# A change to a kernel

A Trainium2 kernel in raw Bass. Each change is traced through the code before it is run; then its result is given, and at the end why.

## The inputs

From the reference program:

~~~python
D_MODEL = 1024
BATCH = 1
SEQ = 256
DEPTH = 1
CHUNK = 64
N_META = 16
Q_BLOCK = 128
ROPE_THETA = 10000.0
NORM_EPS = 1e-6
NEG_INF = -1e30
FOX_HEADS = 8
FOX_HEAD_DIM = 64
DSA_HEADS = 8
Q_RANK = 256
KV_RANK = 128
QK_NOPE_DIM = 64
QK_ROPE_DIM = 32
V_HEAD_DIM = 64
IDX_HEADS = 4
IDX_HEAD_DIM = 64
IDX_ROPE_DIM = 32
IDX_TOPK_MAX = 256
N_EXPERTS = 32
TOP_K = 4
D_EXPERT = D_MODEL
SWIGLU_ALPHA = 1.702
SWIGLU_LIMIT = 7.0
EXPERT_BLOCK = 128
FOX_WIDTH = FOX_HEADS * FOX_HEAD_DIM
DSA_WIDTH = DSA_HEADS * V_HEAD_DIM
IN_SPLITS = (FOX_WIDTH, FOX_WIDTH, FOX_WIDTH, FOX_HEADS, Q_RANK, KV_RANK, QK_ROPE_DIM, IDX_HEAD_DIM, IDX_HEADS, D_MODEL, D_MODEL)
D_IN = sum(IN_SPLITS)
kernel_name = 'hybrid_fox_dsa_moe_meta_layer'
_drawn_inputs = setup_inputs
def setup_inputs(seed: int = 0) -> dict:
    key = jax.random.key(seed)
    ks = jax.random.split(key, 24)
    f32 = jnp.float32
    L = DEPTH
    def nrm(k, shape, scale):
        return jax.random.normal(k, shape, f32) * scale
    def gain(k, shape):
        return 1.0 + 0.02 * jax.random.normal(k, shape, f32)
    return {
        'x': nrm(ks[0], (BATCH, SEQ, D_MODEL), 1.0),
        'meta_tokens': nrm(ks[1], (N_META, D_MODEL), 1.0),
        'norm_mix_g': gain(ks[2], (L, D_MODEL)),
        'w_in': nrm(ks[3], (L, D_MODEL, D_IN), D_MODEL ** -0.5),
        'b_forget': nrm(ks[4], (L, FOX_HEADS), 0.1),
        'q_norm_g': gain(ks[5], (L, Q_RANK)),
        'w_uq': nrm(ks[6], (L, Q_RANK, DSA_HEADS * (QK_NOPE_DIM + QK_ROPE_DIM)), Q_RANK ** -0.5),
        'kv_norm_g': gain(ks[7], (L, KV_RANK)),
        'w_uk': nrm(ks[8], (L, DSA_HEADS, QK_NOPE_DIM, KV_RANK), KV_RANK ** -0.5),
        'w_uv': nrm(ks[9], (L, DSA_HEADS, KV_RANK, V_HEAD_DIM), KV_RANK ** -0.5),
        'w_qidx': nrm(ks[10], (L, Q_RANK, IDX_HEADS * IDX_HEAD_DIM), Q_RANK ** -0.5),
        'kidx_ln_g': gain(ks[11], (L, IDX_HEAD_DIM)),
        'kidx_ln_b': nrm(ks[12], (L, IDX_HEAD_DIM), 0.02),
        'w_branch_a': nrm(ks[13], (L, FOX_WIDTH, D_MODEL), FOX_WIDTH ** -0.5),
        'w_branch_b': nrm(ks[14], (L, DSA_WIDTH, D_MODEL), DSA_WIDTH ** -0.5),
        'w_out': nrm(ks[15], (L, D_MODEL, D_MODEL), D_MODEL ** -0.5),
        'norm_ffn_g': gain(ks[16], (L, D_MODEL)),
        'w_router': nrm(ks[17], (L, D_MODEL, N_EXPERTS), D_MODEL ** -0.5),
        'b_router': nrm(ks[18], (L, N_EXPERTS), 0.01),
        'w_gate_up': nrm(ks[19], (L, N_EXPERTS, D_MODEL, 2 * D_EXPERT), D_MODEL ** -0.5),
        'b_gate_up': nrm(ks[20], (L, N_EXPERTS, 2 * D_EXPERT), 0.01),
        'w_down': nrm(ks[21], (L, N_EXPERTS, D_EXPERT, D_MODEL), D_EXPERT ** -0.5),
        'b_down': nrm(ks[22], (L, N_EXPERTS, D_MODEL), 0.01),
        'norm_final_g': gain(ks[23], (D_MODEL,)),
    }
def setup_inputs(seed=0):
    import zlib
    import numpy as np
    out = dict(_drawn_inputs(seed))
    spreads = {}
    factors = {'kv_norm_g': 3.241, 'b_gate_up': 8.0, 'b_down': 8.0, 'norm_final_g': 2.904}
    for name, (base, spread) in spreads.items():
        noise = np.random.default_rng([zlib.crc32(name.encode()), seed]).standard_normal(out[name].shape)
        drawn = base * np.exp(spread * noise) if base else spread * noise
        out[name] = jnp.asarray(drawn.astype(out[name].dtype))
    for name, factor in factors.items():
        out[name] = (out[name] * factor).astype(out[name].dtype)
    return out
~~~

## The kernel

This version passes the check below. Parts that the changes do not touch are left out, as marked.

~~~python
import concourse.bass as bass
from concourse import mybir
from contextlib import ExitStack
P = 128
D = 1024
SEQ = 256
META = 16
KEYS = META + SEQ
CH = D // P
HEADS = 8
HD = 64
NOPE, ROPE = 64, 32
# ... lines 13 to 16 left out
EXPERTS, TOPK = 32, 4
ARENA = 32352
CAP = 64
PAIRS = EXPERTS // 2
RCOLS = EXPERTS + 2
# ... lines 22 to 24 left out
TAKEN = -3e38
C_QA, C_KA, C_VA, C_MID = 0, 512, 1024, 1536
MID = 8 + QRANK + KVRANK + ROPE + ID + IH
# ... lines 28 to 33 left out
K_ID, K_LT, K_ONE, K_FM, K_CM, K_IOTA, K_COS, K_SIN = 0, 128, 256, 384, 656, 928, 992, 1040
K_THR = 1088
KCOLS = 1092
SLOT = 2048
NSLOT = 8
MIX_LOADS = 24
GU_ROWS = 4
DN_ROWS = 2 * GU_ROWS
EWIDTH = GU_ROWS * 2 * D
ESLOT = 2 * NSLOT * SLOT // EWIDTH
GU_LOADS = CH // GU_ROWS
EXPERT_LOADS = GU_LOADS + 1
PASS_LOADS = EXPERTS * EXPERT_LOADS
PASS_USES = PASS_LOADS // ESLOT
QUARTERS = 4
QWIDTH = EWIDTH // QUARTERS
UNROLL = 2
TURN_LOADS = 2 * UNROLL * EXPERT_LOADS
TURN_USES = TURN_LOADS // ESLOT
TURNS = PAIRS // UNROLL
KEPT_TURN = 5
PIECE = 512
KEPT_FROM = (1, 2)
KEPT_PIECES = [(GU_ROWS - j) * 2 * D // PIECE for j in KEPT_FROM]
KEPT_BASE = (KEPT_PIECES[1], 0)
# ... lines 59 to 65 stand in the diff
BIAS_TURN = KEPT_TURN + 1
LAST_READ = [("mid", 2)] * 2 + [("ka", 1), ("ka", 3), ("qa", 1), ("qa", 3)] + [("va", 2)] * 2 \
    + [("gate", 2 * m + 1) for m in range(8)] + [("ba", 3)] * 2 + [("bb", 3)] * 2 \
# ... lines 69 to 71 left out
def mixer_jobs():
# ... lines 73 to 99 left out
    jobs += [("hT", 0, 0), ("hT", 0, 1), ("hT", 1, 0), ("hT", 1, 1)]
    return jobs
# ... lines 102 to 108 stand in the diff
          norm_final_g, consts, out):
    f32, i32 = mybir.dt.float32, mybir.dt.int32
# ... lines 111 to 116 stand in the diff
        def sb(name, cols, dt=f32):
            return ctx.enter_context(nc.sbuf_tensor(name, [P, cols], dt))
        def sem(name):
            return ctx.enter_context(nc.semaphore(name))
# ... lines 121 to 124 left out
        biasT = sb("biasT", 16 * EXPERTS)
        wr = sb("wr", CH * EXPERTS)
        bfor = sb("bfor", HEADS)
        brt = sb("brt", EXPERTS)
        st = sb("st", 64)
        rk = sb("rk", 8 * EXPERTS)
        gates = sb("gates", 2 * EXPERTS)
# ... lines 132 to 136 left out
        at = [0]
        def take(n):
            at[0] += n
            assert at[0] <= ARENA, at[0]
# ... lines 141 to 166 left out
        at[0] = tail = 15936
# ... lines 168 to 180 left out
        assert at[0] - tail >= NSLOT * SLOT
        more = arena[:, tail:tail + NSLOT * SLOT]
# ... lines 183 to 193 left out
        gain = pr[0:GU_LOADS, 0:GU_ROWS * P]
# ... lines 195 to 201 left out
        at[0] = 0
        hs = take(2 * D).rearrange("p (t n) -> p t n", t=2)
# ... lines 204 to 210 stand in the diff
            take(PIECE)
        small = at[0]
# ... lines 213 to 216 left out
        gz = take(2 * EXPERTS).rearrange("p (t e) -> p t e", t=2)
# ... lines 218 to 222 left out
        at_merged = min(n for n, a in enumerate(kept_at) if a >= merged_end)
        assert at[0] <= tail and kept_at[at_freed] <= freed and kept_at[at_freed + 1] < merged_end
        assert at_merged >= KEPT_BASE[0]
        bdn = arena[0:EXPERTS, kept_at[at_merged]:kept_at[at_merged] + D]
        pickgT = wr[:]
        fold = rk[:, 160:192]
        parts = [biasT[:, t * P:(t + 1) * P] for t in range(2)]
# ... lines 230 to 235 stand in the diff
        gfin = more[:, 3 * D:4 * D]
        ident = kst[:, K_ID:K_ID + P]
# ... lines 238 to 245 left out
        psum = ctx.enter_context(nc.psum_tensor("psum", [P, 8 * 512], f32))
        bank = [psum[:, n * 512:(n + 1) * 512] for n in range(8)]
        def banks(a, b):
            return psum[:, a * 512:b * 512]
        s_x = [sem(f"x_tile{t}_loaded") for t in range(3)]
# ... lines 251 to 255 left out
        s_bias = sem("biases_loaded")
        s_mixw = sem("small_mixer_weights_loaded")
        s_btf = sem("biases_transposed")
        s_bT = sem("biases_in_sbuf")
        s_late = sem("late_vectors_loaded")
        s_wr = sem("router_loaded")
        s_gfin = sem("final_gain_loaded")
# ... lines 263 to 270 stand in the diff
                          for n in range(ESLOT) for q in range(QUARTERS - 1)}
        s_eighth = sem("first_eighth_of_first_slot_used")
        s_seventh = sem("seventh_eighth_of_last_load_loaded")
        filled = [sem(f"bank{n}_filled") for n in range(ROT)]
        emptied = [sem(f"bank{n}_emptied") for n in range(ROT)]
# ... lines 276 to 310 left out
        s_rp = sem("router_partial_sums_ready")
        s_rc = sem("router_partial_sums_in_sbuf")
# ... lines 313 to 320 stand in the diff
        s_mask = sem("router_mask_ready")
        s_np = sem("pass_count_ready")
# ... lines 323 to 339 left out
        s_low = sem("features_of_even_expert_out_of_psum")
# ... lines 341 to 358 left out
        def job_bank(name):
            return bank[JOB[name] % ROT]
        def fill_begin(pe, name):
            n = JOB[name]
            if n >= ROT:
                pe.wait_ge(emptied[n % ROT], n // ROT)
        def fill_end(last, name):
            last.then_inc(filled[JOB[name] % ROT], 1)
        def wait_filled(eng, name):
            eng.wait_ge(filled[JOB[name] % ROT], JOB[name] // ROT + 1)
        def empty_end(last, name):
            last.then_inc(emptied[JOB[name] % ROT], 1)
        def wait_emptied(eng, name):
            eng.wait_ge(emptied[JOB[name] % ROT], JOB[name] // ROT + 1)
        def slot_done(eng, tb, o):
            idx = GU_LOADS + o
            eng.wait_ge(wide_used[idx % ESLOT], tb * (QUARTERS * TURN_USES) + QUARTERS * (idx // ESLOT + 1))
        def cols(first, n):
            return slice(first, first + n) if isinstance(first, int) else bass.ds(first, n)
        def strided(row, c, j):
            return row.rearrange("q (b p j) -> q b j p", p=P, j=j)[:, c // j, c % j, :]
        def slot(n):
            return ring[:, (n % NSLOT) * SLOT:(n % NSLOT + 1) * SLOT]
        def eslot(k):
            home, n = divmod(k % ESLOT, ESLOT // 2)
            return (ring if home else more)[:, n * EWIDTH:(n + 1) * EWIDTH]
# ... lines 385 to 398 left out
        def _(sp):
            sp.dma_start(h1[:, 0:D], x[0, 0:P, :]).then_inc(s_x[0], 16)
            sp.dma_start(kst[:, 0:P], consts[:, 0:P]).then_inc(s_idn, 16)
            first = slot(0)[:, 0:CH * (MID // 2)].rearrange("p (c n) -> p c n", c=CH)
            half = CH // 2
            sp.dma_start(first[:, 0:half, :], w_in_v[:, 0:half, C_MID:C_MID + MID // 2]).then_inc(s_first, 16)
            sp.dma_start(h1[:, D:2 * D], x[0, P:2 * P, :]).then_inc(s_x[1], 16)
            sp.dma_start(first[:, half:CH, :], w_in_v[:, half:CH, C_MID:C_MID + MID // 2]).then_inc(slot_loaded[0], 16)
# ... lines 407 to 424 left out
            def gate_up_rows(e, part):
                r = part * GU_ROWS * P
                return w_gu[0, cols(e, 1), r:r + GU_ROWS * P, :].rearrange("e (p j) n -> p (e j n)", j=GU_ROWS)
            def down_rows(e):
                return w_dn[0, cols(e, 1), :, :].rearrange("e (p j) n -> p (e j n)", j=DN_ROWS)
            def rows_of(idx_less, e0):
                m, part = divmod(idx_less, EXPERT_LOADS)
                return gate_up_rows(e0 + m, part) if part < GU_LOADS else down_rows(e0 + m - 1)
            def slot_free(idx, base):
                sp.wait_ge(wide_used[idx % ESLOT], base + QUARTERS * (idx // ESLOT))
            def part_of(idx, rows, q0, q1, arrived):
                part = slice(q0 * QWIDTH, q1 * QWIDTH)
                sp.dma_start(eslot(idx)[:, part], rows[:, part]).then_inc(arrived, 16)
            def whole_load(idx, base, e0):
# ... lines 439 to 447 stand in the diff
                            sp.wait_ge(s_eighth, passes + 1)
# ... lines 449 to 460 stand in the diff
                    whole = wide_loaded[idx % ESLOT]
                    slot_free(idx, base)
                    rows = rows_of(idx - GU_LOADS, 1) if left else down_rows(EXPERTS - 1)
                    if left >= HALVES:
                        part_of(idx, rows, 0, QUARTERS, whole)
                    elif left >= ESLOT:
                        part_of(idx, rows, 0, 2, half_loaded[left])
                        part_of(idx, rows, 2, QUARTERS, whole)
                    elif left:
                        for q in range(QUARTERS):
                            part_of(idx, rows, q, q + 1, whole if q == QUARTERS - 1 else quarter_loaded[left, q])
                    else:
                        for q in range(QUARTERS - 1):
                            part_of(idx, rows, q, q + 1, quarter_loaded[left, q])
                        sp.dma_start(eslot(idx)[:, 6 * D:7 * D], rows[:, 6 * D:7 * D]).then_inc(s_seventh, 16)
                        sp.dma_start(eslot(idx)[:, 7 * D:8 * D], rows[:, 7 * D:8 * D]).then_inc(whole, 16)
            def loops_of_loads(b, base, first, last):
                with sp.Fori(first, last) as j:
                    turn = j * (QUARTERS * TURN_USES) + base
                    if not isinstance(b, int):
                        turn = sp.snap(turn)
                    for o in range(TURN_LOADS):
                        whole_load(REFILL_END + o, turn, j * (2 * UNROLL) + 1)
            def whole_pass(b):
                base = b * (QUARTERS * PASS_USES)
                if not isinstance(b, int):
                    base = sp.snap(base)
                first_refill(base, b)
                kept_turn = (KEPT_LOAD[0] - REFILL_END) // TURN_LOADS
                assert (KEPT_LOAD[1] - REFILL_END) // TURN_LOADS == kept_turn
                loops_of_loads(b, base, 0, kept_turn)
                for idx in range(REFILL_END + kept_turn * TURN_LOADS, REFILL_END + (kept_turn + 1) * TURN_LOADS):
                    if idx in KEPT_LOAD:
                        slot_free(idx, base)
                        part_of(idx, rows_of(idx - GU_LOADS, 1), 0, KEPT_FROM[KEPT_LOAD.index(idx)],
                                wide_loaded[idx % ESLOT])
                        continue
                    whole_load(idx, base, 1)
                    if idx == KEPT_LOAD[0] + ESLOT:
                        sp.dma_start(bdn, b_dn[0]).then_inc(s_bdn, 16)
                loops_of_loads(b, base, kept_turn + 1, LOAD_TURNS)
                last_loads(base)
            def mixer_slots_free(first, last):
                for n in range(first, last):
                    job = LAST_READ[MIX_LOADS - NSLOT + n]
                    if job is None:
# ... lines 507 to 509 left out
            def last_slot_ahead():
                rows = gate_up_rows(1, 1)
                part_of(3, rows, 0, 2, s_ahead)
                yield
                part_of(3, rows, 2, 3, s_ahead)
# ... lines 515 to 527 stand in the diff
            sp.dma_start(eslot(2), gate_up_rows(1, 0)).then_inc(wide_loaded[2], 16)
            sp.wait_ge(s_mg, 4)
            kept_pieces(at_merged, sum(KEPT_PIECES), 0)
            ahead = last_slot_ahead()
            mixer_slots_free(4, 6)
            next(ahead)
            sp.wait_ge(s_three, 1)
            next(ahead)
            mixer_slots_free(7, 8)
# ... lines 537 to 554 stand in the diff
                    for n in range(at_freed, at_merged):
                        kept_pieces(n, n + 1, 0)
                    whole_pass(b)
            sp.wait_ge(wide_used[0], n_pass * (QUARTERS * PASS_USES))
            sp.dma_start(gfin, norm_final_g.rearrange("(a n) -> a n", a=1).broadcast_to([P, D])).then_inc(s_gfin, 16)
            for n, col in enumerate(OUT_COLS):
# ... lines 561 to 564 left out
        def _(pool):
# ... lines 566 to 580 left out
            pool.dma_start(wr[:].rearrange("p (b n) -> p b n", b=GU_LOADS),
                           w_router[0].rearrange("(b p j) e -> p b (j e)", p=P, j=GU_ROWS)).then_inc(s_wr, 16)
# ... lines 583 to 591 left out
        def _(sc):
            vector_rows(sc, norm_mix_g, V_MIX, CH, s_vec)
            sc.dma_start(gain,
                         norm_ffn_g.rearrange("a (c n) -> (a c) n", c=GU_LOADS)).then_inc(s_vec, 16)
            sc.wait_ge(s_clear, 1)
            sc.activation(st[:, 60:61], st[:, 61:62], ACT.Sqrt)
            for t, (rows, _) in enumerate(TILES):
# ... lines 599 to 603 left out
            def copy_out(name, dst, src):
                wait_filled(sc, name)
                empty_end(sc.activation(dst, src, ACT.Copy), name)
# ... lines 607 to 683 left out
            def output_tile(n):
                sc.wait_ge(s_pv, 2 * n + 2)
                dst = (oaT if n < 2 else obT)[:, 2 * (n % 2):2 * (n % 2) + 2, :]
                sc.activation(dst, bank[6 + n % 2].rearrange("p (c k) -> p c k", c=2), ACT.Copy).then_inc(s_on, 1)
            for i, (b, t, h) in enumerate(ITEMS):
# ... lines 689 to 704 left out
            for t in range(2):
# ... lines 706 to 712 left out
                sc.activation(hs[:, t, :].rearrange("q (b j p) -> q b j p", p=P, j=GU_ROWS),
                              h1[:, t * D:(t + 1) * D].rearrange("q (b p j) -> q b j p", p=P, j=GU_ROWS),
                              ACT.Copy, scale=st[:, 22 + t:23 + t]).then_inc(s_hs, 1)
            for t in range(2):
# ... lines 717 to 722 stand in the diff
                slot_done(sc, tb, o)
                if read is not None:
                    sc.wait_ge(s_act, read)
                sc.activation(gl.rearrange("q (b j p) -> q b j p", p=P, j=DN_ROWS),
                              banks(home, home + 2).rearrange("q (b p j) -> q b j p", p=P, j=DN_ROWS),
                              ACT.Copy).then_inc(s_gl, 1)
# ... lines 729 to 731 left out
            def pick_out(x, home, dst=pickgT):
                sc.wait_ge(s_pgf, x + 1)
                sc.activation(dst[0:CAP, :], bank[home][0:CAP, 0:2 * P], ACT.Copy)
                sc.activation(dst[CAP:2 * CAP, :], bank[home][0:CAP, 0:2 * P], ACT.Copy).then_inc(s_pgt, 1)
            def down_out(tb, o, home):
                slot_done(sc, tb, o)
                sc.activation(yr, bank[home], ACT.Copy).then_inc(s_y, 1)
            def expert_pair(tb, u, last):
# ... lines 740 to 751 left out
                rows_out(tb, o + 4, 2, a + 2)
                pick_out(a + 1, 7)
# ... lines 754 to 767 stand in the diff
                    for u in range(UNROLL):
                        expert_pair(tb, u, False)
                sc.wait_ge(s_gzf, b + 1)
                sc.activation(gT, bank[1][0:EXPERTS, 0:2 * P], ACT.Copy).then_inc(s_gT, 1)
                with sc.Fori(BIAS_TURN, TURNS - 1) as j:
                    tb = sc.snap(b * TURNS + j)
                    for u in range(UNROLL):
                        expert_pair(tb, u, False)
                tb = sc.snap(b * TURNS + (TURNS - 1))
# ... lines 777 to 779 left out
            for t in range(2):
                sc.wait_ge(s_acc[t], n_pass * EXPERTS)
# ... lines 782 to 788 left out
            for n, col in enumerate(OUT_COLS):
                sc.activation(fin[:, 1, col], fin[:, 1, col], ACT.Copy, scale=st[:, 31:32]).then_inc(s_fin1, 1)
# ... lines 791 to 793 left out
        def _(dve):
            v = nc.vector
            chain = [0]
            def link(ins):
                chain[0] += 1
                ins.then_inc(s_dch, 1)
                dve.wait_ge(s_dch, chain[0])
            def scaled(dst, src, vec, cols):
                return v.tensor_tensor(dst, src, vec.unsqueeze(2).broadcast_to([P] + cols), ALU.mult)
            def rope4(dst1, dst2, x1, x2, c, s, tmp):
# ... lines 804 to 807 left out
                link(v.tensor_tensor(d_, x2, c, ALU.mult))
                v.tensor_tensor(dst1, a, b_, ALU.subtract)
                return v.tensor_tensor(dst2, c_, d_, ALU.add)
            def input_scale(t):
# ... lines 812 to 819 left out
                link(ins)
# ... lines 821 to 832 left out
            def scaled_features(t):
# ... lines 834 to 836 left out
                v.tensor_tensor(xnT[:, :, col:col + rows], xr[:, :, t * P:(t + 1) * P],
                                bank[7 - t][:, 0:P].unsqueeze(1).broadcast_to([P, CH, P]), ALU.mult).then_inc(s_xn, 1)
# ... lines 839 to 890 left out
            v.tensor_tensor(lte, ltri, ident, ALU.add).then_inc(s_lte, 1)
# ... lines 892 to 924 left out
            for t in range(2):
                w = WIDTH[t]
                for h in range(IH):
                    n = t * IH + h
                    wait_emptied(dve, ("dots", t, h))
                    base = cmask[:, KEYS - w:KEYS] if h == 0 else isc[:, t, 0:w]
# ... lines 931 to 941 left out
            for i in range(len(ITEMS) + 2):
# ... lines 943 to 950 left out
                    ins = v.tensor_tensor_reduce(out=sm[:, i % 3, 0:w], in0=job_bank(("S", i))[:, 0:w],
                                                 in1=mask, scale=-scale, scalar=3e38, op0=ALU.add,
                                                 op1=ALU.min, accum_out=st[:, 16 + i % 3:17 + i % 3])
# ... lines 954 to 963 left out
                if i >= 2:
                    k = i - 2
                    _, t, h = ITEMS[k]
# ... lines 967 to 1004 left out
            def gathered_first(n):
                dve.wait_ge(s_gath, n * 2 + 1)
                for k in range(2):
                    scaled(xg[:, 2 * k:2 * k + 2, :], bank[0][:, 256 * k:256 * (k + 1)].rearrange("p (c j) -> p c j", c=2),
                           vT[:, V_FFN + 2 * k:V_FFN + 2 * k + 2], [2, P]).then_inc(s_xg if k else s_xg0, 1)
            def gathered(n, first=0):
                for k in range(first, 2):
                    dve.wait_ge(s_gath, n * 2 + (k + 1))
                    scaled(xg[:, 4 * k:4 * k + 4, :], bank[k].rearrange("p (c j) -> p c j", c=4),
# ... lines 1014 to 1023 left out
            def features_out(t, n):
                name = ("hT", t, n)
                wait_filled(dve, name)
                src = job_bank(name).rearrange("p (c k) -> p c k", c=4)
                empty_end(scaled(hT[:, 4 * n:4 * n + 4, t * P:(t + 1) * P], src,
# ... lines 1029 to 1036 left out
            def partial_sums_out(t):
                dve.wait_ge(s_rp, t + 1)
                v.tensor_copy(parts[t], bank[7 - t][:, 256:256 + P]).then_inc(s_rc, 1)
            def choose(t):
                dve.wait_ge(s_rt, t + 1)
                link(v.scalar_tensor_tensor(lg[:, t, :], bank[7 - t][:, 0:EXPERTS], st[:, 22 + t:23 + t],
                                            brt[:], ALU.mult, ALU.add))
                link(v.max(st[:, 40:48], lg[:, t, :]))
                link(v.match_replace(wk[:, 32 * t:32 * t + 32], st[:, 36:44], lg[:, t, :], TAKEN))
# ... lines 1046 to 1049 left out
            def rank_tile(t):
                dve.wait_ge(s_rank, t + 1)
                v.scalar_tensor_tensor(rk3[:, t, 0:EXPERTS], bank[7][:, 64 + 32 * t:96 + 32 * t], RANK0,
                                       msk[:, 32 * t:32 * t + 32], ALU.add, ALU.mult).then_inc(s_rkt, 1)
                dve.wait_ge(s_rkt, t + 1)
# ... lines 1055 to 1062 stand in the diff
            add_projected(1, 0)
            features_out(0, 1)
            row_scale(0)
# ... lines 1066 to 1069 left out
            rank_tile(0)
            features_out(1, 1)
            row_scale(1)
# ... lines 1073 to 1079 stand in the diff
            v.tensor_copy(npi[:], st[:, 49:50]).then_inc(s_np, 1)
            dve.wait_ge(s_np, 1)
            n_pass = dve.value_load(npi[0:1, 0:1], min_val=1, max_val=SEQ // CAP)
            bias = biasT[:].rearrange("p (m e) -> p m e", e=EXPERTS)
            STEPS, FIRST_STEPS = 3, 1 + 4 + 4
            TURN_STEPS = 2 * UNROLL * STEPS
            PASS_STEPS = FIRST_STEPS + (EXPERTS - 1) * STEPS + 1
            def gate_weights(mlink, b):
                dve.wait_ge(s_rex, 2)
                mlink(v.tensor_tensor(ex, ex, msk, ALU.mult))
                mlink(v.tensor_reduce(st[:, 26:28], ex.rearrange("p (t e) -> p t e", t=2), AX.X, ALU.add))
# ... lines 1091 to 1097 stand in the diff
                def mlink(ins):
                    step[0] += 1
                    ins.then_inc(s_moe, 1)
                    dve.wait_ge(s_moe, first + step[0])
# ... lines 1102 to 1111 left out
            def clamped(mlink, x, e, home, read=None, count=None, glu=glu):
                rows = banks(home, home + 2).rearrange("p (m j) -> p m j", m=8)
# ... lines 1114 to 1118 left out
                if read is None:
# ... lines 1120 to 1123 left out
                if read is not None:
                    dve.wait_ge(read, count)
# ... lines 1126 to 1130 left out
            def add_rows(x):
                for t in range(2):
                    dve.wait_ge(s_sc, x * 2 + (t + 1))
                    half = h1[:, t * D:(t + 1) * D]
                    v.tensor_tensor(half, half, banks(4 + 2 * t, 6 + 2 * t), ALU.add).then_inc(s_acc[t], 1)
                for t in range(2):
                    dve.wait_ge(s_acc[t], x + 1)
            def add_last_rows(x, b):
                for t in range(2):
                    for n in range(2):
# ... lines 1141 to 1144 left out
                        part = h1[:, t * D + n * 512:t * D + (n + 1) * 512]
                        ins = v.tensor_tensor(part, part, bank[4 + 2 * t + n], ALU.add)
# ... lines 1147 to 1168 left out
            with dve.Fori(0, n_pass) as b:
# ... lines 1170 to 1172 left out
                v.memset(st[:, 51:52], 0.0).then_inc(s_low, 1)
# ... lines 1174 to 1183 left out
                for t in range(2):
                    dve.wait_ge(s_bm, b * 2 + (t + 1))
                    half = h1[:, t * D:(t + 1) * D]
                    v.tensor_tensor(half, half, banks(4 + 2 * t, 6 + 2 * t), ALU.add).then_inc(s_ba[t], 1)
# ... lines 1188 to 1211 left out
        def _(pe):
            mm = nc.tensor.matmul
            tr = nc.tensor.transpose
            def loaded(n):
                pe.wait_ge(slot_loaded[n % NSLOT], 16 * (n // NSLOT + 1))
            def used(last, n):
                last.then_inc(wide_used[n % ESLOT], 1)
# ... lines 1219 to 1505 left out
            def project(t, n, c0, c1):
# ... lines 1507 to 1509 left out
                for c in range(c0, c1):
# ... lines 1511 to 1514 left out
                    ins = mm(job_bank(name), gaS[:, c, t * P:(t + 1) * P], w[:, n * 512:(n + 1) * 512],
# ... lines 1516 to 1519 left out
            def residual_features(t, n):
                name = ("hT", t, n)
                fill_begin(pe, name)
                wait_emptied(pe, ("out", t, n))
                for c in range(4):
                    ins = tr(job_bank(name)[:, c * P:(c + 1) * P],
                             strided(h1[:, t * D:(t + 1) * D], 4 * n + c, GU_ROWS), ident)
                fill_end(ins, name)
            def route(t, n):
                wait_emptied(pe, ("hT", t, n))
                wrv = wr[:].rearrange("p (c e) -> p c e", c=CH)
                for g in range(4):
                    c = 4 * n + g
                    ins = mm(bank[7 - t][32 * g:32 * g + EXPERTS, 256:256 + P], wrv[:, c, :],
                             hT[:, c, t * P:(t + 1) * P], start=n == 0, stop=n == 1)
                if n == 1:
                    ins.then_inc(s_rp, 1)
            def route_sum(t):
                pe.wait_ge(s_fold, 1)
                pe.wait_ge(s_rc, t + 1)
                mm(bank[7 - t][:, 0:EXPERTS], parts[t], fold, start=True, stop=True).then_inc(s_rt, 1)
            def gather(k):
                for c in range(4):
                    for t in range(2):
                        ins = mm(bank[k][:, c * P:(c + 1) * P], hs[:, t, (4 * k + c) * P:(4 * k + c + 1) * P],
                                 pick[:, t, :], start=t == 0, stop=t == 1)
                ins.then_inc(s_gath, 1)
            def gather_first(t, k, c0=0, c1=4):
                for c in range(c0, c1):
                    ins = mm(bank[k][:, c * P:(c + 1) * P], hs[:, t, (4 * k + c) * P:(4 * k + c + 1) * P],
# ... lines 1550 to 1565 left out
            route(0, 0)
            route(0, 1)
# ... lines 1568 to 1594 stand in the diff
            wait_emptied(pe, last_jobs[0])
# ... lines 1596 to 1612 stand in the diff
                wait_emptied(pe, last_jobs[n])
            def features(x, home):
                pe.wait_ge(s_gl, x + 1)
                for m in range(CH):
                    ins = tr(bank[home + m // 4][:, (m % 4) * P:(m % 4 + 1) * P], gl[:, m * P:(m + 1) * P], ident)
                ins.then_inc(s_tf, 1)
            def arrived(tb, o):
# ... lines 1620 to 1626 stand in the diff
                pe.wait_ge(half_loaded[left], ahead[0])
            def gate_up(tb, o, e, home, fresh, between, before_end, kept=None, ending=False,
                        first_pass_rows=None):
                for c in range(CH):
                    k, j = divmod(c, GU_ROWS)
                    if c == 0 and first_pass_rows is not None:
                        pe.wait_ge(s_xg0, first_pass_rows)
                    elif c == (2 if first_pass_rows is not None else 0) or c == 4:
                        if fresh is not None:
                            pe.wait_ge(s_xg, fresh + (c // 4 + 1))
                    if ending and j == 0:
                        first_half(o + k)
                    if j == (GU_ROWS // 2 if ending else 0):
                        arrived(tb, o + k)
                        if o + k == GU_LOADS - 1 and e == 1:
                            pe.wait_ge(s_ahead, ahead[1])
                    if c == CH - 1:
# ... lines 1644 to 1649 stand in the diff
                    for n in range(2):
                        for h in range(2):
                            part = w[:, h * D + n * 512:h * D + (n + 1) * 512]
# ... lines 1653 to 1658 stand in the diff
                            ins.then_inc(s_eighth, 1)
                    used(ins, idx)
                    if c == 1 and first_pass_rows is not None:
                        gather_first(1, 1)
                    if c == 3 and between is not None:
                        between()
            def pick_rows(x, e, home=7):
                for t in range(2):
                    ins = tr(bank[home][0:CAP, t * P:(t + 1) * P], pickg[:, e, t, :], ident)
                ins.then_inc(s_pgf, 1)
            def down_chunk(c, w, first, last, home=1, rows=glu):
                for n in range(2):
                    ins = mm(bank[home][n * CAP:(n + 1) * CAP, :], rows[:, c * CAP:(c + 1) * CAP],
                             w[:, n * 512:(n + 1) * 512], start=first, stop=last)
                return ins
            def down(tb, o, x, ending=False):
# ... lines 1675 to 1679 left out
                idx = GU_LOADS + o
                for c in range(CH):
                    if ending and c == CH // 2:
                        arrived(tb, o)
                    ins = down_chunk(c, eslot(idx)[:, c * D:(c + 1) * D], c == 0, c == CH - 1)
                    if c % 2 == 1:
                        used(ins, idx)
            def scatter(x, picked=pickgT, each_bank=False):
                pe.wait_ge(s_pgt, x + 1)
                pe.wait_ge(s_y, x + 1)
                for t in range(2):
                    for n in range(2):
                        ins = mm(bank[4 + 2 * t + n], picked[n * CAP:(n + 1) * CAP, t * P:(t + 1) * P],
                                 yr[n * CAP:(n + 1) * CAP, :], start=True, stop=True)
# ... lines 1694 to 1696 left out
            ahead, passes, kept_loads = [None, None], [None], [None]
            def expert_pair(tb, u, ending=False, kept=None):
# ... lines 1699 to 1709 left out
                pe.wait_ge(s_low, g + 1)
# ... lines 1711 to 1723 left out
            def end_part(idx, c, parts, b):
                left, q = PASS_LOADS - 1 - idx, c * QUARTERS // parts
                if c * QUARTERS % parts:
                    if left == 0 and c == CH - 1:
                        pe.wait_ge(wide_loaded[idx % ESLOT], b * (16 * PASS_USES) + 16 * PASS_USES)
                elif left == 0 and q == QUARTERS - 1:
                    pe.wait_ge(s_seventh, ahead[0])
                elif q < QUARTERS - 1:
                    pe.wait_ge(quarter_loaded[left, q], ahead[0])
                else:
                    pe.wait_ge(wide_loaded[idx % ESLOT], b * (16 * PASS_USES) + 16 * PASS_USES)
            def end_down(idx, b, c0, c1, home, rows):
                for c in range(c0, c1):
                    end_part(idx, c, CH, b)
                    ins = down_chunk(c, eslot(idx)[:, c * D:(c + 1) * D], c == 0, c == CH - 1, home, rows)
                    if c % 2 == 1:
                        used(ins, idx)
            def last_pair(tb, b):
# ... lines 1742 to 1744 left out
                first = PASS_LOADS - ESLOT
                pe.wait_ge(s_low, g + 1)
                for c in range(CH):
                    k, j = divmod(c, GU_ROWS)
                    idx = first + k
                    end_part(idx, j, GU_ROWS, b)
                    if c == CH - 1:
                        pe.wait_ge(s_pkg, g + 1)
                    for n in range(2):
                        for h in range(2):
                            ins = mm(bank[2 + n][h * CAP:(h + 1) * CAP, :], xg[:, c, CAP:2 * CAP],
                                     eslot(idx)[:, (2 * j + h) * D + n * 512:(2 * j + h) * D + (n + 1) * 512],
# ... lines 1757 to 1762 left out
                end_down(first + 2, b, 0, CH, 1, glu)
                pe.wait_ge(s_act, x + 2)
                end_down(first + 3, b, 0, CH // 4, 0, glu_end)
                pe.wait_ge(s_lin, g + 1)
                scatter(x)
                end_down(first + 3, b, CH // 4, CH, 0, glu_end)
# ... lines 1769 to 1773 left out
                gather_first(0, 1)
            with pe.Fori(0, n_pass) as b:
# ... lines 1776 to 1789 stand in the diff
                    for u in range(UNROLL):
                        expert_pair(tb, u)
                passes[0] = None
                tb = pe.snap(b * TURNS + KEPT_TURN)
                for u in range(UNROLL):
                    expert_pair(tb, u, False, u)
                for t in range(2):
                    ins = tr(bank[1][0:EXPERTS, t * P:(t + 1) * P], gz[:, t, :], ident)
                ins.then_inc(s_gzf, 1)
                pe.wait_ge(s_bdn, ahead[0])
# ... lines 1800 to 1802 left out
                for t in range(2):
                    for n in range(2):
                        ins = mm(bank[4 + 2 * t + n], gT[:, t * P:(t + 1) * P], bdn[:, n * 512:(n + 1) * 512],
                                 start=True, stop=True)
                    ins.then_inc(s_bm, 1)
                with pe.Fori(BIAS_TURN, TURNS - 1) as j:
                    tb = pe.snap(b * TURNS + j)
                    for u in range(UNROLL):
                        expert_pair(tb, u)
                tb = pe.snap(b * TURNS + (TURNS - 1))
                expert_pair(tb, 0, True)
                last_pair(tb, b)
                for t in range(2):
                    pe.wait_ge(s_acc[t], x + EXPERTS)
# ... lines 1817 to 1820 left out
def _constants(np):
# ... lines 1822 to 1832 left out
    for t, (rows, col) in enumerate(TILES):
# ... lines 1834 to 1859 left out
~~~

## The check

Each version is built for the chip and then run in the instruction-level simulator with its race detector on. The run must end, and the outputs must be finite and agree with the reference within bounds. A version can fail by a data race, a semaphore race, a deadlock, NaN or inf, wrong values, a read of memory that it has not written, or a refusal by the build. The simulator fills memory that was never written with NaN and refuses most reads of bytes that still belong to an earlier tile. The race detector takes semaphore waits and drains, with what follows from them, as order. Queue order serves between TensorE's matmuls and transposes, except in the row-tile case below; on another engine it does not order a compute instruction's write after an earlier compute instruction's read, whatever the distance. It also counts as data races, when nothing orders them, two engines on one PSUM bank and 32-partition quadrant, reads included; two matmuls from different row tiles of one tiling mode into one bank and quadrant; and two Pool instructions in which different Q7 cores both read or both write the same 16 partitions, the cores being counted from each operand's start partition. A wait on an engine's compute instruction covers its earlier compute instructions. Most reads of SBUF or PSUM bytes last written under another tensor's name are refused, padding included.

## Change 1, to the kernel above

~~~diff
--- before.py
+++ after.py
@@ -59,7 +59,8 @@
 KEPT_LOADS = 5
 KEPT_EXPERT = 2 * UNROLL * KEPT_TURN + 1
 REFILL_END = 3 * ESLOT
-REFILL_PARTS = (QUARTERS, 2, 2)
+REFILL_ENDS = ((1, 2, 3, 4), (2, 3), (1, 2, 4), (4,), (4,), (2, 4), (2, 4), (4,))
+HELD_ROW = CH - 1
 HALVES = TURN_LOADS - GU_LOADS
 LOAD_TURNS = (PASS_LOADS - ESLOT - REFILL_END) // TURN_LOADS
 KEPT_LOAD = [GU_LOADS + EXPERT_LOADS * (KEPT_EXPERT + 2 * u - 1) + 1 for u in range(UNROLL)]
@@ -102,7 +103,7 @@
 def attention_items():
     return [(b, t, 2 * pair + u) for b in range(2) for pair in range(HEADS // 2) for u in range(2) for t in range(2)]
 WARM_UP = 2
-WARM_GAP = 2
+BIAS_GAPS = (5, 4, 4, 3)
 ROT = 6
 def build(nc, x, meta, w_in, b_forget, w_uq, w_uk, w_uv, w_qidx, kln_g, kln_b, w_a, w_b, w_out,
           norm_mix_g, norm_ffn_g, q_norm_g, kv_norm_g, w_router, b_router, w_gu, b_gu, w_dn, b_dn,
@@ -111,6 +112,7 @@
     ALU, ACT, AX = mybir.AluOpType, mybir.ActivationFunctionType, mybir.AxisListType
     JOBS = mixer_jobs()
     JOB = {name: n for n, name in enumerate(JOBS)}
+    BIAS_BANK = JOB[("out", 1, 0)] % ROT
     ITEMS = attention_items()
     ctx = ExitStack()
     with ctx:
@@ -204,7 +206,7 @@
         hT = take(2 * D)
         gl, glu, lin = hT[:, 0:D], hT[:, D:D + 512], hT[:, D + 512:2 * D]
         sg = gl[:, 0:512]
-        braw = [hT[32 * n:32 * n + EXPERTS, D:2 * D] for n in (1, 2)]
+        held = hT[:, 0:2 * D]
         hT = hT.rearrange("p (c k) -> p c k", c=CH)
         early = at[0]
         while at[0] < freed:
@@ -230,6 +232,7 @@
         glu_end, pickgT_end = squares[:, 0:512], squares[:, 512:512 + 2 * P]
         gT = kst[0:EXPERTS, K_LT:K_LT + 2 * P]
         yr = kst[:, K_FM:K_FM + 512]
+        braw = yr
         OUT_COLS = (slice(0, 256), slice(256, D))
         fin = more[:, 0:2 * D].rearrange("p (t n) -> p t n", t=2)
         spare = more[:, 2 * D:3 * D]
@@ -263,8 +266,11 @@
         slot_loaded = [sem(f"slot{n}_loaded") for n in range(NSLOT)]
         wide_loaded = [sem(f"wide_slot{n}_loaded") for n in range(ESLOT)]
         wide_used = [sem(f"wide_slot{n}_used") for n in range(ESLOT)]
-        part_loaded = [sem(f"first_parts_of_slot{n}_loaded") for n in range(len(REFILL_PARTS))]
+        part_loaded = {n: sem(f"first_parts_of_refill{n}_loaded")
+                       for n, ends in enumerate(REFILL_ENDS) if len(ends) > 1}
         s_kept = sem("kept_gate_up_rows_loaded")
+        s_held = sem("last_rows_of_first_expert_loaded")
+        s_early = sem("last_quarter_of_first_rows_of_third_expert_loaded")
         s_ahead = sem("first_half_of_last_slot_loaded")
         half_loaded = {n: sem(f"first_half_of_load{n}_before_the_end_loaded") for n in range(ESLOT, HALVES)}
         quarter_loaded = {(n, q): sem(f"quarter{q}_of_load{n}_before_the_end_loaded")
@@ -313,8 +319,6 @@
         s_fold = sem("four_identities_side_by_side_ready")
         s_rt = sem("router_products_ready")
         s_rank = sem("ranks_counted")
-        s_count = sem("rows_of_all_experts_counted")
-        s_top = sem("places_above_the_largest_logits_ready")
         s_rkt = sem("rank_table_ready")
         s_rmx = sem("router_maximum_ready")
         s_rex = sem("router_exp_ready")
@@ -439,9 +443,9 @@
                 slot_free(idx, base)
                 sp.dma_start(eslot(idx), rows_of(idx - GU_LOADS, e0)).then_inc(wide_loaded[idx % ESLOT], 16)
             def first_refill(base, passes):
-                for n, parts in enumerate(REFILL_PARTS):
-                    idx, per = ESLOT + n, QUARTERS // parts
-                    for q in range(per, QUARTERS + 1, per):
+                for n, ends in enumerate(REFILL_ENDS):
+                    idx, done = ESLOT + n, 0
+                    for q in ends:
                         if n == 0 and q == 1:
                             dst, src = (a[:, 0:QWIDTH].rearrange("p (h n) -> p h n", h=2)
                                         for a in (eslot(idx), rows_of(idx - GU_LOADS, 1)))
@@ -449,12 +453,12 @@
                             sp.dma_start(dst[:, :, 0:512], src[:, :, 0:512]).then_inc(part_loaded[0], 16)
                             sp.wait_ge(wide_used[0], base + 1)
                             sp.dma_start(dst[:, :, 512:D], src[:, :, 512:D]).then_inc(part_loaded[0], 16)
-                            continue
-                        sp.wait_ge(wide_used[n], base + q)
-                        part_of(idx, rows_of(idx - GU_LOADS, 1), q - per, q,
-                                wide_loaded[n] if q == QUARTERS else part_loaded[n])
-                for idx in range(ESLOT + len(REFILL_PARTS), REFILL_END):
-                    whole_load(idx, base, 1)
+                        else:
+                            sp.wait_ge(wide_used[idx % ESLOT], base + QUARTERS * (idx // ESLOT - 1) + q)
+                            part_of(idx, rows_of(idx - GU_LOADS, 1), done, q,
+                                    wide_loaded[idx % ESLOT] if q == ends[-1] else part_loaded[n])
+                        done = q
+                assert ESLOT + len(REFILL_ENDS) == REFILL_END
             def last_loads(base):
                 for idx in range(REFILL_END + LOAD_TURNS * TURN_LOADS, PASS_LOADS):
                     left = PASS_LOADS - 1 - idx
@@ -515,13 +519,24 @@
                 yield
                 part_of(3, rows, 3, QUARTERS, wide_loaded[3])
                 yield
+            def first_rows():
+                sp.dma_start(eslot(0), gate_up_rows(0, 0)).then_inc(wide_loaded[0], 16)
+                yield
+                part_of(1, gate_up_rows(0, 1), 0, 3, wide_loaded[1])
+                part_of(1, gate_up_rows(2, 0), 3, QUARTERS, s_early)
+                yield
+            def held_row():
+                rows = gate_up_rows(0, 1)
+                sp.dma_start(held, rows[:, 3 * QWIDTH:QUARTERS * QWIDTH]).then_inc(s_held, 16)
             def kept_pieces(n0, n1, u):
                 col = KEPT_FROM[u] * 2 * D + PIECE * (n0 - KEPT_BASE[u])
                 sp.dma_start(arena[:, kept_at[n0]:kept_at[n0] + PIECE * (n1 - n0)],
                              gate_up_rows(KEPT_EXPERT + 2 * u, 1)[:, col:col + PIECE * (n1 - n0)]).then_inc(s_kept, 16)
             sp.wait_ge(s_pv, len(ITEMS) // 4)
-            for idx in range(2):
-                sp.dma_start(eslot(idx), gate_up_rows(0, idx)).then_inc(wide_loaded[idx], 16)
+            for n in range(4):
+                sp.dma_start(braw[32 * n:32 * n + EXPERTS, :], b_gu[0, :, n * 512:(n + 1) * 512]).then_inc(s_bias, 16)
+            for _ in first_rows():
+                pass
             kept_pieces(0, KEPT_BASE[0], 1)
             kept_pieces(KEPT_BASE[0], at_freed, 0)
             mixer_slots_free(0, 4)
@@ -537,18 +552,24 @@
             next(ahead)
             for n in range(at_freed, at_merged):
                 kept_pieces(n, n + 1, 0)
+            sp.wait_ge(s_rp, 2)
+            held_row()
             whole_pass(0)
             sp.wait_ge(s_np, 1)
             n_pass = sp.value_load(npi[0:1, 0:1], min_val=1, max_val=SEQ // CAP)
             with sp.If(n_pass > 1):
                 with sp.Fori(1, n_pass) as b:
+                    first = first_rows()
                     for idx in range(ESLOT):
                         sp.wait_ge(wide_used[idx], b * (QUARTERS * PASS_USES))
-                        if idx < 3:
-                            sp.dma_start(eslot(idx), gate_up_rows(idx // 2, idx % 2)).then_inc(wide_loaded[idx], 16)
+                        if idx < 2:
+                            next(first)
+                        elif idx == 2:
+                            sp.dma_start(eslot(2), gate_up_rows(1, 0)).then_inc(wide_loaded[2], 16)
                         else:
                             for _ in last_slot_ahead():
                                 pass
+                    held_row()
                     kept_pieces(0, KEPT_BASE[0], 1)
                     kept_pieces(KEPT_BASE[0], at_freed, 0)
                     kept_pieces(at_merged, sum(KEPT_PIECES), 0)
@@ -717,6 +738,8 @@
                 sc.wait_ge(s_rmx, t + 1)
                 sc.activation(rk[:, 64 + 32 * t:96 + 32 * t], rk[:, 32 * t:32 * t + 32], ACT.Exp,
                               bias=st[:, 24 + t:25 + t]).then_inc(s_rex, 1)
+            sc.wait_ge(s_btf, 1)
+            sc.activation(biasT[:], bank[BIAS_BANK], ACT.Copy).then_inc(s_bT, 1)
             sc.wait_ge(s_np, 1)
             n_pass = sc.value_load(npi[0:1, 0:1], min_val=1, max_val=SEQ // CAP)
             def rows_out(tb, o, home, read=None):
@@ -754,14 +777,7 @@
                 down_out(tb, o + 5, 1)
                 sigmoid(a + 2)
             with sc.Fori(0, n_pass) as b:
-                sc.wait_ge(s_low, b * PAIRS + 1)
-                for n in range(2):
-                    sc.dma_start(braw[n], b_gu[0, :, n * D:(n + 1) * D]).then_inc(s_bias, 16)
                 rows_out(sc.snap(b * TURNS), -1, 6)
-                sc.wait_ge(s_btf, b + 1)
-                sc.activation(biasT[:].rearrange("p (h n) -> p h n", h=2),
-                              banks(0, 2).rearrange("p (h n) -> p h n", h=2)[:, :, 0:CH * EXPERTS],
-                              ACT.Copy).then_inc(s_bT, 1)
                 sigmoid(b * EXPERTS)
                 with sc.Fori(0, BIAS_TURN) as j:
                     tb = sc.snap(b * TURNS + j)
@@ -1055,8 +1071,7 @@
                 pick_tile(t, slice(0, 2)).then_inc(s_pick0, 1)
             v.tensor_reduce(fold, ident.rearrange("p (g e) -> p e g", g=P // EXPERTS), AX.X,
                             ALU.add).then_inc(s_fold, 1)
-            v.memset(st[:, 36:40], 3e38).then_inc(s_top, 1)
-            dve.wait_ge(s_top, 1)
+            link(v.memset(st[:, 36:40], 3e38))
             add_projected(0, 0)
             add_projected(0, 1)
             features_out(0, 0)
@@ -1073,7 +1088,7 @@
             partial_sums_out(1)
             choose(1)
             rank_tile(1)
-            dve.wait_ge(s_count, 1)
+            dve.wait_ge(s_rank, 3)
             link(v.tensor_reduce(st[:, 48:49], bank[6][:, 128:160], AX.X, ALU.max))
             link(v.tensor_tensor(st[:, 52:56], thr, st[:, 48:49].broadcast_to([P, SEQ // CAP]), ALU.is_lt))
             link(v.tensor_reduce(st[:, 49:50], st[:, 52:56], AX.X, ALU.add))
@@ -1091,7 +1106,7 @@
                 mlink(v.reciprocal(st[:, 26:28], st[:, 26:28]))
                 mlink(v.tensor_tensor(gt3, ex.rearrange("p (t e) -> p t e", t=2),
                                       st[:, 26:28].unsqueeze(2).broadcast_to([P, 2, EXPERTS]), ALU.mult))
-                dve.wait_ge(s_bT, b + 1)
+                dve.wait_ge(s_bT, 1)
                 v.tensor_scalar(gz, gt3, st[:, 50:51], None, ALU.mult)
             def expert_steps(first):
                 step = [0]
@@ -1568,27 +1583,30 @@
             residual_features(1, 0)
             route_sum(0)
             project(1, 1, 6, 8)
-            def bias_features():
-                for m in range(2 * CH):
-                    h, c = divmod(m, CH)
-                    part = slice(32 * (h + 1), 32 * (h + 1) + EXPERTS)
-                    ins = tr(bank[h][:, c * EXPERTS:(c + 1) * EXPERTS], strided(braw[h], c, DN_ROWS),
-                             ident[part, part])
-                ins.then_inc(s_btf, 1)
+            bias_parts = [(c, q) for c in range(DN_ROWS) for q in range(2)]
+            bias_done = [0]
+            biased = bank[BIAS_BANK].rearrange("p (h c e) -> p h c e", h=2, c=CH)
+            pieces = ident.rearrange("p (h q e) -> p h q e", h=2, q=2)
+            def bias_features(count):
+                if bias_done[0] == 0:
+                    pe.wait_ge(s_bias, 64)
+                for c, q in bias_parts[bias_done[0]:bias_done[0] + count]:
+                    ins = mm(biased[64 * q:64 * (q + 1), :, c, :], braw.rearrange("k (p j) -> k j p", j=DN_ROWS)[:, c, :],
+                             pieces[:, :, q, :], start=True, stop=True)
+                bias_done[0] += count
+                if bias_done[0] == len(bias_parts):
+                    ins.then_inc(s_btf, 1)
             last_jobs = {JOB[name] % ROT: name for name in JOBS[-ROT:]}
             pe.wait_ge(s_mask, 1)
             mk = [rk[:, 192 + 32 * t:224 + 32 * t] for t in range(2)]
             rb = bank[7]
             mm(rb[:, 64:96], ltri, mk[0], start=True, stop=True)
             mm(rb[:, 96:128], ones, mk[0], start=True, stop=False).then_inc(s_rank, 1)
-            def stay_warm(n):
-                for _ in range(n):
-                    mm(bank[1][:, 0:P], ident, ident, start=True, stop=True)
-            wait_emptied(pe, last_jobs[1])
-            stay_warm(WARM_GAP)
+            wait_emptied(pe, ("out", 1, 0))
+            bias_features(BIAS_GAPS[0])
             residual_features(1, 1)
             route(1, 0)
-            stay_warm(WARM_GAP)
+            bias_features(BIAS_GAPS[1])
             route(1, 1)
             pe.wait_ge(s_pick0, 1)
             pe.wait_ge(s_hs, 1)
@@ -1596,17 +1614,18 @@
             gather_first(0, 0, 0, 2)
             route_sum(1)
             gather_first(0, 0, 2, 4)
-            stay_warm(WARM_GAP)
+            bias_features(BIAS_GAPS[2])
             pe.wait_ge(s_mask, 2)
             mm(rb[:, 96:128], ltri, mk[1], start=False, stop=True).then_inc(s_rank, 1)
             for t in range(2):
                 ins = mm(bank[6][:, 128:160], ones, mk[t], start=t == 0, stop=t == 1)
-            ins.then_inc(s_count, 1)
+            ins.then_inc(s_rank, 1)
             gather_first(0, 1, 0, 2)
             pe.wait_ge(s_pick0, 2)
             pe.wait_ge(s_hs, 2)
             gather_first(1, 0)
             gather_first(0, 1, 2, 4)
+            bias_features(BIAS_GAPS[3])
             pe.wait_ge(s_np, 1)
             n_pass = pe.value_load(npi[0:1, 0:1], min_val=1, max_val=SEQ // CAP)
             for n in range(2, ROT):
@@ -1620,7 +1639,7 @@
                 idx = GU_LOADS + o
                 pe.wait_ge(wide_loaded[idx % ESLOT], tb * (16 * TURN_USES) + 16 * (idx // ESLOT + 1))
                 n = idx - ESLOT
-                if 0 <= n < len(REFILL_PARTS) and passes[0] is not None:
+                if n in part_loaded and passes[0] is not None:
                     pe.wait_ge(part_loaded[n], passes[0][n])
             def first_half(o):
                 left = PASS_LOADS - 1 - (TURNS - 1) * TURN_LOADS - GU_LOADS - o
@@ -1644,6 +1663,9 @@
                         before_end()
                     idx = GU_LOADS + o + k
                     w = eslot(idx)[:, 2 * j * D:2 * (j + 1) * D]
+                    if o + k == GU_LOADS + 1 and e == 0 and j == GU_ROWS - 1:
+                        pe.wait_ge(s_early, ahead[0])
+                    is_held = first_pass_rows is not None and c == HELD_ROW
                     is_kept = kept is not None and k == 1 and j >= KEPT_FROM[kept]
                     if is_kept and kept == 0 and j == KEPT_FROM[0]:
                         pe.wait_ge(s_kept, kept_loads[0])
@@ -1653,6 +1675,8 @@
                             if is_kept:
                                 piece = kept_at[KEPT_BASE[kept] + (j - KEPT_FROM[kept]) * 4 + 2 * h + n]
                                 part = arena[:, piece:piece + PIECE]
+                            elif is_held:
+                                part = held[:, h * D + n * 512:h * D + (n + 1) * 512]
                             ins = mm(bank[home + n][h * CAP:(h + 1) * CAP, :], xg[:, c, e * CAP:(e + 1) * CAP],
                                      part, start=c == 0, stop=c == CH - 1)
                         if c == n == 0 and first_pass_rows is not None:
@@ -1776,14 +1800,14 @@
                 x = pe.snap(b * EXPERTS)
                 ahead[0] = pe.snap(b * 16 + 16)
                 ahead[1] = pe.snap(b * 32 + 32)
-                arrivals = (QUARTERS, 1, 1)
-                passes[0] = [pe.snap(b * (16 * n) + 16 * n) for n in arrivals]
-                def biases_loaded():
-                    pe.wait_ge(s_bias, b * 32 + 32)
+                arrivals = [len(ends) - 1 + (n == 0) for n, ends in enumerate(REFILL_ENDS)]
+                passes[0] = [pe.snap(b * (16 * n) + 16 * n) if n else None for n in arrivals]
+                def held_row_loaded():
+                    pe.wait_ge(s_held, ahead[0])
                 kept_loads[0] = pe.snap(b * (16 * KEPT_LOADS) + 16 * KEPT_LOADS)
-                gate_up(pe.snap(b * TURNS), -GU_LOADS, 0, 6, x, None, biases_loaded,
+                gate_up(pe.snap(b * TURNS), -GU_LOADS, 0, 6, x, None, held_row_loaded,
                         first_pass_rows=pe.snap(b + 1))
-                bias_features()
+                pe.wait_ge(s_bT, 1)
                 features(x, 4)
                 with pe.Fori(0, KEPT_TURN) as j:
                     tb = pe.snap(b * TURNS + j)
~~~

### Trace

1. The hunks in order.
- `REFILL_ENDS`, `HELD_ROW` = 7, `BIAS_GAPS`, `BIAS_BANK` are new constants.
- `braw` leaves `hT` and becomes `yr` (512 columns of `kst`). `held` is all 2048 columns of `hT`, which also hold `gl`, `glu`, `lin`.
- New `s_held`, `s_early`; `part_loaded` is a dict; `s_count`, `s_top` go.
- `first_refill` covers loads 4 to 11 and splits 4, 5, 6, 9 and 10 of them into parts.
- SP: four bias DMAs, `first_rows`, `held_row` after `s_rp >= 2`, and again in later passes.
- ScalarE: one copy of `bank[BIAS_BANK]` to `biasT` before the loop; the in-loop `s_low` wait, DMAs and copy go.
- VectorE: `link` on the memset, `s_rank >= 3`, `s_bT >= 1`.
- TensorE: bias matmuls replace `stay_warm`; `s_early`, `s_held`, `s_bT` waits; `held` feeds chunk 7.

2. Sizes. EWIDTH = 8192, ESLOT = 32768/8192 = 4, QWIDTH = 2048, REFILL_END = 12. The assert gives 4 + 8 = 12. `held` has 2048 columns, one quarter. TURN_LOADS = 12, TURN_USES = 3.

3. Are slot contents right? Load idx maps through `rows_of(idx - 2, 1)`: idx 4 is down(0), idx 5 gate_up(2,0), idx 6 gate_up(2,1). For n = 1, ends (2,3): quarters 0–2 of slot 1, the last on `wide_loaded[1]`. Quarter 3 of gate_up(2,0) is placed earlier by `part_of(1, gate_up_rows(2, 0), 3, QUARTERS, s_early)`. Expert 0 chunk 7 (k = 1, j = 3) reads `held`, which carries quarter 3 of gate_up(0,1). For expert 2, idx = 5 means o + k = 3 = `GU_LOADS + 1`, and j = 3 waits on `s_early >= 16b+16`. In later turns this wait is already met. The data match.

4. Refill waits. `base + 4*(idx//4 - 1) + q`: idx 4–7 wait for base + q, idx 8–11 for base + 4 + q. With q = 4 this equals `slot_free`: base + 4*(idx//4). `used(ins, idx)` still fires on chunk 7, so slot 1 counts four per use. Each load still gives one `wide_loaded` increment of 16.

5. `part_loaded` counts. arrivals: n0 = 3+1 = 4, n1 = 1, n2 = 2, n3 = n4 = 0, n5 = n6 = 1, n7 = 0. The DMAs: n0 two eighths plus q = 2, 3, which is 4; n2 q = 1, 2, which is 2. `arrived` waits for the full totals (64, 16, 32, 16, 16 in pass 0), so no partial count of shared DMAs is used. Semaphores exist exactly for n with a nonzero arrival count.

6. Bias values. `braw` partition 32n+e holds `b_gu[e, 512n:512n+512]`. lhsT is `[128, 64]`, column p at 8p + c. `pieces[:, :, q, :]` picks ident columns 64h+32q+e, so n = 2h+q. Output partition 64q+p, column (h, c, e) holds bias h*1024 + 8*(64q+p) + c, the earlier `strided(..., DN_ROWS)` layout, m = 8h + c. All 16 parts (5+4+4+3) cover the 512 columns on 128 partitions. Each matmul is its own group, so cleared bits in that bank harm nothing. K = 128 everywhere, so only column tiles differ. `pe.wait_ge(s_bias, 64)` waits for all four DMAs.

7. Which bank is `BIAS_BANK`? The order of the "out" jobs is left out. Issue order shows project(1,1) last, then hT(1,0), hT(1,1); `wait_emptied(pe, last_jobs[0])` precedes gathers into bank 0. `last_jobs[1]` was waited on before `residual_features(1, 1)`, so it is not hT(1,1). If the four "out" jobs directly precede the four hT jobs, ("out",1,0) shares its bank with hT(1,1)'s position minus 5: positions j, j+1 (out 1,1), j+2..j+5 (hT). The last six jobs then cover six banks, and ("out",1,0) is the last user of its bank. `wait_emptied(pe, ("out", 1, 0))` clears it for the matmuls. The copy-out is after `s_btf`, and PE waits `s_bT >= 1` before `features(x, 4)`. Banks 0 and 1 are gathered into earlier; the bank number cannot be formed from the printed lines.

8. The removed `wait_emptied(pe, last_jobs[1])`. Does `gather_first(0, 1, 0, 2)` into bank 1 lose cover? `route(1, 0)` and `route(1, 1)` wait for hT(1,0) and hT(1,1) emptied, on VectorE, whose earlier `add_projected` and `features_out` calls are covered by those waits. Bank 1 is ordered.

9. Is `held` ordered after reads of `hT` in pass 0? `held_row` writes all 2048 columns. `hT` is `p (c k)` with k = 256, both tiles. SP waits only `s_rp >= 2`. In `route`, `if n == 1: ins.then_inc(s_rp, 1)`: route(0,1) gives 1, route(1,1) gives 2, the last router read. The writes by `features_out` precede via `wait_emptied`. This closes.

10. Is `gl` written after PE reads `held`? `rows_out(tb, -1, 6)` does `slot_done`: idx = 1, `wide_used[1] >= 4` in pass 0, the increment on chunk 7's last matmul. MATMULs complete in program order, per the Trainium skill, "TensorE: Matmul & The Clock Gate". `glu` and `lin` follow `features`, after `s_gl`. Both are ordered.

11. Later passes. `held_row` follows `wide_used[idx] >= 96b` for all four slots. Those are PE increments, the final one on `end_down(first + 3, ...)`, after `pe.wait_ge(s_act, x + 2)` and `pe.wait_ge(s_lin, g + 1)`. PE reads of `glu` precede it in queue order. The last `gl`/`sg`/`lin` readers on VectorE feed `glu_end`, signalled by `s_act`, which plausibly covers them; those lines are left out. The old `s_low` wait on ScalarE guarded bias DMAs into `glu`/`lin`; `gl` in pass b is now ordered behind chunk 7, which follows the held DMA. A second pass needs an expert with over 64 of 256 tokens where the mean is 32, which is improbable.

12. Is `kst[:, K_FM:K_FM+512]` free when the bias DMAs land? Columns 384–895 cover the FoX mask (384–655) and `cmask` from K_CM = 656 to 895. The DMA waits only `s_pv >= len(ITEMS)//4` = 32/4 = 8. `output_tile(n)` waits `s_pv >= 2n+2` for n = 0..3, so 8 is the final count: all items finished their PV products. Each follows its softmax and its `tensor_tensor_reduce` with `in1=mask`, so mask reads are ordered. `cmask` is read in the indexer loop on VectorE, printed before the attention loop and so covered by the later instruction's signal. Any other reader is in left-out lines. The name is `kst` throughout.

13. `yr` is later written by `down_out` after `slot_done`, a PE increment after the bias matmuls. `biasT` also holds `parts`, read by `route_sum`, which precedes `s_btf` in PE order; VectorE's writes are covered by `s_rc`.

14. `s_rank`: three PE increments in order; waits at 1, 2, 3 are each met by one instruction. After the third, bank 6 is read as before. Deadlock: SP's `s_rp` wait needs nothing issued after it; ScalarE's `s_btf` wait precedes `s_np` on both engines, and the `hs` and exp work PE needs comes earlier. VectorE's `s_bT` wait lies after `s_np`.

15. Forecast. No printed line shows a fault. The riskiest access is the `held` DMA over `hT`, closed by `sp.wait_ge(s_rp, 2)` and `slot_done`; next the bias DMA over the masks, closed by the final `s_pv` count. The bank number and the strided matmul output remain unconfirmed. The version is expected to pass.

Verdict before the run: it passes the check (chance of passing: 72 in 100).

### Result

The version passed the check. It also gave the right result on a Trainium2 chip.

## Why change 1 passed

A near version failed with a data race:

~~~text
PsumBankConflict: PSUM bank conflict (core 0): PE WRITE(psum) and the earlier PE WRITE(psum) both use PSUM bank 3, partitions 0-31, and nothing orders them: the earlier instruction is PE instruction #676 and engine PE is only synchronized with PE instructions through #671. PSUM collision: two Tensor Engine matmuls from different row tiles (stationary operands at SBUF partitions 0 and 64, tiling mode 32x64) write the same PSUM bank quadrant (partitions 0-63 and 0-63) without ordering. The PE array runs different row tiles of one tiling mode concurrently; on trn2 this is NRT error 1004 (PSUM_COLLISION) at 4 or more fp32 columns per matmul and silently wrong sums at 1-2 columns.
[cut]
~~~

From that version to this one (the hunks that bear on the fault; 2 others are left out):

~~~diff
--- before.py
+++ after.py
@@ -233,5 +233,5 @@
         gT = kst[0:EXPERTS, K_LT:K_LT + 2 * P]
         yr = kst[:, K_FM:K_FM + 512]
-        braw = [yr[32 * n:32 * n + EXPERTS, :] for n in range(4)]
+        braw = yr
         OUT_COLS = (slice(0, 256), slice(256, D))
         fin = more[:, 0:2 * D].rearrange("p (t n) -> p t n", t=2)
@@ -1584,15 +1584,14 @@
             route_sum(0)
             project(1, 1, 6, 8)
-            bias_parts = [(n // 2, n % 2, c) for c in range(DN_ROWS) for n in (0, 2, 1, 3)]
+            bias_parts = [(c, q) for c in range(DN_ROWS) for q in range(2)]
             bias_done = [0]
+            biased = bank[BIAS_BANK].rearrange("p (h c e) -> p h c e", h=2, c=CH)
+            pieces = ident.rearrange("p (h q e) -> p h q e", h=2, q=2)
             def bias_features(count):
                 if bias_done[0] == 0:
                     pe.wait_ge(s_bias, 64)
-                for h, q, c in bias_parts[bias_done[0]:bias_done[0] + count]:
-                    part = slice(32 * (2 * h + q), 32 * (2 * h + q) + EXPERTS)
-                    m = h * CH + c
-                    ins = mm(bank[BIAS_BANK][64 * q:64 * (q + 1), m * EXPERTS:(m + 1) * EXPERTS],
-                             braw[2 * h + q].rearrange("e (p j) -> e j p", j=DN_ROWS)[:, c, :], ident[part, part],
-                             start=True, stop=True)
+                for c, q in bias_parts[bias_done[0]:bias_done[0] + count]:
+                    ins = mm(biased[64 * q:64 * (q + 1), :, c, :], braw.rearrange("k (p j) -> k j p", j=DN_ROWS)[:, c, :],
+                             pieces[:, :, q, :], start=True, stop=True)
                 bias_done[0] += count
                 if bias_done[0] == len(bias_parts):
~~~

The bias matmuls were the likeliest place to break, because all of them write `bank[BIAS_BANK]`, with only queue order between those of one `bias_features` call. The rule, given by the check, the message and the Trainium skill ("PSUM — Partial Sum Buffer") alike, is that matmuls from different row tiles of one tiling mode may not share a bank and quadrant without a wait or an explicit drain.

The near version sliced `braw` into four 32-partition pieces and walked `n in (0, 2, 1, 3)`. Neighbours (h, q) = (0, 0) and (1, 0) take `braw[0]` and `braw[2]`, at partitions 0 and 64. Both write output partitions 0–63 of one bank. Each stationary operand is 32 rows by 64 columns, matching "tiling mode 32x64", so the pair named is likely such neighbours. At 32 columns each, the message and the skill predict error 1004; no chip run of that version is shown.

With `braw = yr`, each stationary operand spans all 128 partitions, so there is one row tile. `pieces[:, :, q, :]` picks identity columns 64h+32q+e, which selects partition 32(2h+q)+e. In their place in the array the 16 matmuls differ only in column tile, `biased[64 * q:64 * (q + 1), :, c, :]`, and queue order suffices. The chip run also gave the right result.

The trace in hindsight. Step 7 is false in one point: the issue order is not project(1,1) and then hT(1,0), since the printed code issues `residual_features(1, 0)` and `route_sum(0)` before `project(1, 1, 6, 8)`; the conclusion does not rest on it. Step 6 decided it: "K = 128 everywhere, so only column tiles differ" closes the fault of the near version, although step 15 ranked the `held` and mask DMAs as riskier.

Step 7 guessed the job order; the near version's message points to bank 3 as the likely `BIAS_BANK`. Steps 8, 10, 11 and 12 rested partly on left-out lines. The pass settles the pass-0 orderings for the race detector, and the chip run settles the strided matmul output. No result shows that a second pass ran, so the later `held_row()` of step 11 stays open.

To carry over. When several matmuls are packed into one PSUM bank with only queue order between them, list each stationary operand's start partition and row count beside the output quadrants. Different row tiles of one tiling mode writing one bank and quadrant need a wait, an explicit drain, separate banks or quadrants, or to be brought to one row tile, while matmuls spanning all 128 rows that differ only in column tile do not.
